# A change to a kernel

A Trainium2 kernel in Tile. Each change is traced through the code before it is run; then its result is given, and at the end why.

## The inputs

From the reference program:

~~~python
D_MODEL = 1024
BATCH = 1
SEQ = 1024
DEPTH = 2
N_EVEN = (DEPTH + 1) // 2
N_ODD = DEPTH // 2
RMS_EPS = 1e-6
GDN_HEADS = 4
GDN_DK = 128
GDN_DV = 128
GDN_QK_W = GDN_HEADS * GDN_DK
GDN_V_W = GDN_HEADS * GDN_DV
GDN_CONV = 4
GDN_CHUNK = 64
POOL_WINDOWS = (2, 4, 8, 16)
POOL_GROUPS = len(POOL_WINDOWS)
POOL_GROUP_W = 128
POOL_W = POOL_GROUPS * POOL_GROUP_W
EVEN_QKV = 2 * GDN_QK_W + GDN_V_W
EVEN_IN = EVEN_QKV + GDN_V_W + 2 * GDN_HEADS + POOL_W
EVEN_OUT = GDN_V_W + POOL_W
DIL_PATTERNS = ((128, 1), (512, 4), (2048, 16))
ATT_GROUPS = len(DIL_PATTERNS)
ATT_HEADS = 8
ATT_DH = 128
ATT_W = ATT_HEADS * ATT_DH
ODD_IN = ATT_GROUPS * 3 * ATT_W
ATT_BLOCK = 128
D_FF = 2816
FFN_CONV = 3
kernel_name = "hybrid_gdn_pool_dilated_alibi_convffn"
_drawn_inputs = setup_inputs
def setup_inputs(seed: int = 0) -> dict:
    key = jax.random.key(seed)
    ks = jax.random.split(key, 24)
    f32 = jnp.float32
    D = D_MODEL
    def nrm(k, shape, s):
        return jax.random.normal(k, shape, f32) * s
    dt = jnp.exp(jax.random.uniform(ks[10], (N_EVEN, GDN_HEADS), f32,
                                    math.log(1e-3), math.log(1e-1)))
    return {
        "x": nrm(ks[0], (BATCH, SEQ, D), 1.0),
        "c": nrm(ks[1], (BATCH, D), 1.0),
        "ada_w": nrm(ks[2], (DEPTH, D, 6 * D), 0.5 * D ** -0.5),
        "ada_b": nrm(ks[3], (DEPTH, 6 * D), 0.01),
        "norm_mix": 1.0 + nrm(ks[4], (DEPTH, D), 0.02),
        "norm_ffn": 1.0 + nrm(ks[5], (DEPTH, D), 0.02),
        "ev_w_in": nrm(ks[6], (N_EVEN, D, EVEN_IN), D ** -0.5),
        "ev_w_out": nrm(ks[7], (N_EVEN, EVEN_OUT, D), EVEN_OUT ** -0.5),
        "gdn_conv_w": nrm(ks[8], (N_EVEN, GDN_CONV, EVEN_QKV), GDN_CONV ** -0.5),
        "gdn_a_log": jnp.log(jax.random.uniform(ks[9], (N_EVEN, GDN_HEADS), f32, 1.0, 16.0)),
        "gdn_dt_bias": dt + jnp.log(-jnp.expm1(-dt)),
        "gdn_norm": 1.0 + nrm(ks[11], (N_EVEN, GDN_DV), 0.02),
        "pool_w": nrm(ks[12], (N_EVEN, POOL_GROUPS, POOL_GROUP_W, POOL_GROUP_W), POOL_GROUP_W ** -0.5),
        "pool_scale": 1.0 + nrm(ks[13], (N_EVEN, POOL_W), 0.1),
        "od_w_in": nrm(ks[14], (N_ODD, D, ODD_IN), D ** -0.5),
        "od_w_out": nrm(ks[15], (N_ODD, ATT_W, D), ATT_W ** -0.5),
        "att_q_norm": 1.0 + nrm(ks[16], (N_ODD, ATT_DH), 0.02),
        "att_k_norm": 1.0 + nrm(ks[17], (N_ODD, ATT_DH), 0.02),
        "ffn_w_up": nrm(ks[18], (DEPTH, D, 2 * D_FF), D ** -0.5),
        "ffn_conv_w": nrm(ks[19], (DEPTH, FFN_CONV, D_FF), FFN_CONV ** -0.5),
        "ffn_conv_b": nrm(ks[20], (DEPTH, D_FF), 0.01),
        "ffn_w_down": nrm(ks[21], (DEPTH, D_FF, D), D_FF ** -0.5),
    }
def setup_inputs(seed=0):
    import zlib
    import numpy as np
    out = dict(_drawn_inputs(seed))
    spreads = {}
    factors = {'ada_b': 3.697,
     'norm_mix': 8.0,
     'norm_ffn': 6.731,
     'gdn_a_log': 2.943,
     'gdn_norm': 8.0,
     'pool_scale': 2.89,
     'att_q_norm': 8.0,
     'att_k_norm': 8.0,
     'ffn_conv_b': 21.677}
    for name, (base, spread) in spreads.items():
        noise = np.random.default_rng([zlib.crc32(name.encode()), seed]).standard_normal(out[name].shape)
        drawn = base * np.exp(spread * noise) if base else spread * noise
        out[name] = jnp.asarray(drawn.astype(out[name].dtype))
    for name, factor in factors.items():
        out[name] = (out[name] * factor).astype(out[name].dtype)
    return out
~~~

## The kernel

This version passes the check below. Parts that the changes do not touch are left out, as marked.

~~~python
from contextlib import ExitStack
import concourse.bass as bass
import concourse.tile as tile
from concourse import mybir
from concourse.bass import ds
from concourse.masks import make_identity
from concourse._compat import with_exitstack
F32 = mybir.dt.float32
F32R = mybir.dt.float32r
I32 = mybir.dt.int32
AF = mybir.ActivationFunctionType
ALU = mybir.AluOpType
PSUM = bass.MemoryType.PSUM
DRAM = bass.MemoryType.DRAM
P = 128
T = 1024
D = 1024
KT = D // P
TT = T // P
HALF = 512
EPS = 1e-6
NH = 4
HA = 8
DFF = 2816
NJ = DFF // P
DILS = (1, 4, 16)
WINDOWS = (2, 4, 8, 16)
NEG = -1e30
@with_exitstack
def trunk(ctx, tc, x, c, ada_w, ada_b, norm_mix, norm_ffn, ev_w_in, ev_w_out, gdn_conv_w,
# ... lines 31 to 33 left out
    pool = lambda name, bufs=1, **kw: ctx.enter_context(tc.tile_pool(name=name, bufs=bufs, **kw))
    cst = pool("cst")
    pw = pool("pw")
# ... lines 37 to 42 left out
    def nm(s):
        n_ids[0] += 1
        return f"{s}_{n_ids[0]}"
    def tmp(tag, shape, bufs, dt=F32, pl=None):
        return (pl or pt).tile(list(shape), dt, tag=tag, name=nm(tag), bufs=bufs)
    def big(dt=F32, s="big"):
        return pb.tile([P, T], dt, tag="big", name=nm(s), bufs=24)
    def mm_ps():
        return psm.tile([P, T], F32, tag="mm", name=nm("mm"))
    def s_ps():
        return pss.tile([P, HALF], F32, tag="s", name=nm("sp"))
    def raw_tile():
        return pw.tile([P, HALF], F32, tag="raw", name=nm("raw"), bufs=4)
    def t2k():
        return tmp("t2k", [P, HALF], 8)
    HS = [slice(0, HALF), slice(HALF, T)]
    def blk4(t):
        return [t[:, u * P:(u + 1) * P] for u in range(4)]
    MM = 0.216
    def drain(gen):
        for _ in gen:
            pass
    def weave(chain, dense):
        for need in chain:
            if callable(need):
                while not need():
                    assert next(dense) is not None or need()
                continue
            t = 0.0
            while t < need:
                c = next(dense, None)
                if c is None:
                    break
                t += c
    back = []
    beat = [0]
    def bg(n):
        while n and back:
            if next(back[0], 0) == 0:
                back.pop(0)
            else:
                n -= 1
    def rsqrt(y, xv, scale, a):
        nc.vector.tensor_scalar(out=xv, in0=xv, scalar1=scale, scalar2=EPS, op0=ALU.mult, op1=ALU.add)
        yi = y.bitcast(I32)
        nc.vector.tensor_scalar(out=yi, in0=xv.bitcast(I32), scalar1=1, scalar2=-1,
                                op0=ALU.logical_shift_right, op1=ALU.bitwise_xor)
        nc.vector.tensor_scalar(out=yi, in0=yi, scalar1=0x5F3759E0, scalar2=None, op0=ALU.add)
        for _ in range(3):
            nc.vector.scalar_tensor_tensor(out=a, in0=y, scalar=-0.5, in1=xv, op0=ALU.mult, op1=ALU.mult)
            nc.vector.tensor_tensor(out=a, in0=a, in1=y, op=ALU.mult)
            nc.vector.scalar_tensor_tensor(out=y, in0=a, scalar=1.5, in1=y, op0=ALU.add, op1=ALU.mult)
    ident = cst.tile([P, P], F32, name="ident")
    make_identity(nc, ident)
    ones = cst.tile([P, P], F32, name="ones")
    nc.gpsimd.memset(ones, 1.0)
    GE = ALU.is_ge
    cols = cst.tile([P, 512], F32, name="cols")
    col_at = {}
    rows_wanted = [
        ("ada_b0", ada_b[0:1].rearrange("l (r p) -> (l r) p", p=P), 48),
        ("ada_b1", ada_b[1:2].rearrange("l (r p) -> (l r) p", p=P), 48),
        ("norm_mix", norm_mix.rearrange("l (r p) -> (l r) p", p=P), 16),
        ("norm_ffn", norm_ffn.rearrange("l (r p) -> (l r) p", p=P), 16),
        ("conv", gdn_conv_w[0].rearrange("k (r p) -> (k r) p", p=P), 48),
        ("pool_scale", pool_scale.rearrange("l (r p) -> (l r) p", p=P), 4),
        ("gdn_norm", gdn_norm, 1),
        ("att_q", att_q_norm, 1),
        ("att_k", att_k_norm, 1),
        ("fw0", ffn_conv_w[0].rearrange("k (r p) -> (k r) p", p=P), 66),
        ("fb0", ffn_conv_b[0:1].rearrange("l (r p) -> (l r) p", p=P), 22),
        ("fw1", ffn_conv_w[1].rearrange("k (r p) -> (k r) p", p=P), 66),
        ("fb1", ffn_conv_b[1:2].rearrange("l (r p) -> (l r) p", p=P), 22),
    ]
    def load_cols():
        groups, used = [[]], 0
        for it in rows_wanted:
            if used + it[2] > P:
                groups.append([])
                used = 0
            groups[-1].append(it)
            used += it[2]
        at = 0
        for g in groups:
            rt = t2k()[:, :P]
            n = sum(i[2] for i in g)
            r = 0
            for name, src, k in g:
                nc.sync.dma_start(rt[r:r + k, :], src)
                col_at[name] = at + r
                r += k
            ps = s_ps()
            nc.tensor.transpose(ps[:, :n], rt[:n, :], ident[:n, :n])
            nc.vector.tensor_copy(cols[:, at:at + n], ps[:, :n])
            at += n
    def colv(name, i, n=1):
        a = col_at[name] + i
        return cols[:, a:a + n]
    lo_eng = [nc.gpsimd]
    last_w = [None]
    def split(dst_hi, dst_lo, src, eng):
        nc.scalar.activation(dst_hi, src, AF.Copy)
        eng.tensor_tensor(out=dst_lo, in0=src, in1=dst_hi, op=ALU.subtract)
    def granule(src, shape=None):
        raw = raw_tile()
        last_w[0] = nc.sync.dma_start(raw if shape is None else raw.rearrange(shape[0], **shape[1]), src)
        hi = pw.tile([P, HALF], F32R, tag="whi", name=nm("whi"), bufs=9)
        lo = pw.tile([P, HALF], F32R, tag="wlo", name=nm("wlo"), bufs=9)
        split(hi, lo, raw, lo_eng[0])
        return hi, lo
    def unit_c(w, c0):
        blocks = []
        for g in range(0, KT, 4):
            hi, lo = granule(w[g * P:(g + 4) * P, c0:c0 + P].rearrange("(k p) c -> p k c", p=P),
                             ("p (k c) -> p k c", dict(k=4)))
            blocks += list(zip(blk4(hi), blk4(lo)))
        return blocks
    def mm3(ps, wb, mov, first, last):
        (wh, wl), (mh, ml) = wb, mov
        nc.tensor.matmul(ps, wh, mh, start=first, stop=False)
        nc.tensor.matmul(ps, wh, ml, start=False, stop=False)
        nc.tensor.matmul(ps, wl, mh, start=False, stop=last)
    def units(pss_, blocks, h, halves=(0, 1), ks=range(KT), half_outer=False):
        order = [(k, hf) for hf in halves for k in ks] if half_outer else [(k, hf) for k in ks for hf in halves]
        for k, hf in order:
            for ps, wb in zip(pss_, blocks):
                mm3(ps[:, HS[hf]], wb[k], (h[k][0][:, HS[hf]], h[k][1][:, HS[hf]]), k == 0, k == KT - 1)
                beat[0] += 1
                if beat[0] % 6 == 0:
                    bg(1)
                yield 3 * MM
    def update(rows, hid, gate, xt, order, wide=False, done=None):
        wb = []
        for r in rows:
            g = [granule(r[:, q * HALF:(q + 1) * HALF]) for q in range(2)]
            wb.append([(a, b) for hi, lo in g for a, b in zip(blk4(hi), blk4(lo))])
        n = len(rows)
        ps = None
        for o, hf in order:
            s = HS[hf]
            if wide:
                ps = mm_ps() if hf == 0 else ps
                p = ps[:, s]
            else:
                p = s_ps()
            for i in range(n):
                mm3(p, wb[i][o], hid[i][hf], i == 0, i == n - 1)
                if i < n - 1:
                    yield 3 * MM
            if not wide:
                nc.vector.scalar_tensor_tensor(out=xt[o][:, s], in0=p, scalar=gate[:, o:o + 1], in1=xt[o][:, s],
                                               op0=ALU.mult, op1=ALU.add)
            elif hf:
                nc.vector.scalar_tensor_tensor(out=xt[o], in0=ps, scalar=gate[:, o:o + 1], in1=xt[o],
                                               op0=ALU.mult, op1=ALU.add)
            if done:
                done(o, hf)
            beat[0] += 1
            if beat[0] % 6 == 0:
                bg(1)
            yield 3 * MM
    BY_TILE = [(o, hf) for o in range(KT) for hf in range(2)]
    BY_HALF = [[(o, hf) for o in range(KT)] for hf in range(2)]
    def row_blocks(w, ks):
        return [w[k * P:(k + 1) * P, :] for k in ks]
    cs = cst.tile([P, KT], F32, name="cs")
    mod = [cst.tile([P, 48], F32, name=f"mod{l}") for l in range(2)]
    def ada_steps(l, secs, raw_of):
        for s in secs:
            acc = tmp("ada_acc", [P, HALF], 2)
            for k in range(KT):
                raw = raw_of()
                nc.sync.dma_start(raw, ada_w[l].rearrange("(p k) n -> p k n", k=KT)[:, k, s * P:s * P + HALF])
                if k == 0:
                    nc.vector.tensor_scalar(out=acc, in0=raw, scalar1=cs[:, 0:1], scalar2=None, op0=ALU.mult)
                else:
                    nc.vector.scalar_tensor_tensor(out=acc, in0=raw, scalar=cs[:, k:k + 1], in1=acc,
                                                   op0=ALU.mult, op1=ALU.add)
                yield 1
            ps = s_ps()
            for j in range(4):
                nc.tensor.matmul(ps[:, j:j + 1], acc[:, j * P:(j + 1) * P], ones[:, 0:1], start=True, stop=True)
            nc.vector.tensor_tensor(out=mod[l][:, s:s + 4], in0=ps[:, :4], in1=colv(f"ada_b{l}", s, 4), op=ALU.add)
            yield 1
    def norm_vec(l, which):
        name, s = (("norm_mix", 0), ("norm_ffn", 24))[which]
        a = cst.tile([P, KT], F32, name=f"nA{l}{which}")
        nc.vector.scalar_tensor_tensor(out=a, in0=mod[l][:, s + 8:s + 16], scalar=1.0, in1=colv(name, l * 8, 8),
                                       op0=ALU.add, op1=ALU.mult)
        return a, mod[l][:, s:s + 8]
    def h_tiles():
        return [(big(F32R, "hh"), big(F32R, "hl")) for _ in range(KT)]
    def squares():
        acc = {}
        def add(xt, k, hf, eng=None):
            s = HS[hf]
            if hf not in acc:
                acc[hf] = t2k()
                nc.scalar.activation(acc[hf], xt[k][:, s], AF.Square)
            else:
                sq = t2k()
                nc.scalar.activation(sq, xt[k][:, s], AF.Square)
                (eng or nc.vector).tensor_tensor(out=acc[hf], in0=acc[hf], in1=sq, op=ALU.add)
        return acc, add
    def rstd_row(acc):
        ps = s_ps()
        for u, au in enumerate(blk4(acc)):
            nc.tensor.matmul(ps[:, u:u + 1], au, ones[:, 0:1], start=True, stop=True)
        sv, rs, sa = (tmp("rs", [P, 4], 6) for _ in range(3))
        nc.vector.tensor_copy(sv, ps[:, :4])
        rsqrt(rs, sv, 1.0 / D, sa)
        yield 4.5
        rstd = s_ps()
        for u, ru in enumerate(blk4(rstd)):
            nc.tensor.matmul(ru, rs[:, u:u + 1].to_broadcast([P, P]), ident, start=True, stop=True)
        return rstd
    def normed(xt, vec, h, hf, rstd, ks=range(KT)):
        a, b = vec
        s = HS[hf]
        for k in ks:
            t = t2k()
            nc.vector.tensor_tensor(out=t, in0=xt[k][:, s], in1=rstd, op=ALU.mult)
            nc.scalar.activation(t, t, AF.Identity, scale=a[:, k:k + 1], bias=b[:, k:k + 1])
            hh, hl = h[k]
            nc.vector.tensor_copy(hh[:, s], t)
            nc.gpsimd.tensor_tensor(out=hl[:, s], in0=t, in1=hh[:, s], op=ALU.subtract)
    def norm(xt, vec, h, hf, acc):
        yield 1.5
        rstd = yield from rstd_row(acc[hf])
        normed(xt, vec, h, hf, rstd)
        yield 2.5
    osp = dram.tile([8, P, T], F32, name="osp")
    osp2 = dram.tile([4, P, T], F32, name="osp2")
    osc = [dram.tile([T, HA, 130], F32, name=f"os{g}") for g in range(3)]
    xs = [dram.tile([KT, P, T], F32, name=f"xs{i}") for i in range(2)]
    def spill(d, xt):
        for k in range(KT):
            nc.sync.dma_start(d[k], xt[k])
    def reload(d):
        xt = [big(F32, "xr") for _ in range(KT)]
        for k in range(KT):
            nc.sync.dma_start(xt[k], d[k])
        return xt
    def edge(rows, hid, gate, xt, vec, h):
        acc, add = squares()
        tl = update(rows, hid, gate, xt, BY_HALF[0] + BY_HALF[1], done=lambda o, hf: add(xt, o, hf))
        for _ in range(len(rows) * KT):
            next(tl)
        weave(norm(xt, vec, h, 0, acc), tl)
        drain(tl)
        return acc
    def halves(hi, lo):
        return [(hi[:, s], lo[:, s]) for s in HS]
    def from_dram(d):
        src = big()
        nc.sync.dma_start(src, d)
        hi, lo = big(F32R, "oh"), big(F32R, "ol")
        split(hi, lo, src, nc.gpsimd)
        return halves(hi, lo)
    def even(h, pq, pk):
        w = ev_w_in[0]
        ready = set()
        qkv, zs, res = {}, {}, {}
        with tc.tile_pool(name="pe", bufs=1) as pe:
            def et(tag, bufs, shape=(P, HALF)):
                return tmp(tag, shape, bufs, pl=pe)
            def small(s, n=NH):
                return et(s, 1, (P, TT, n))
            def conv_silu(ps, r):
                t = big()
                o = big(F32, "qkv")
                nc.scalar.activation(t, ps, AF.Copy, scale=colv("conv", 36 + r))
                for i in (1, 2, 3):
                    nc.vector.scalar_tensor_tensor(out=t[:, i:], in0=ps[:, :T - i], scalar=colv("conv", (3 - i) * 12 + r),
                                                   in1=t[:, i:], op0=ALU.mult, op1=ALU.add)
                nc.scalar.activation(o, t, AF.Silu)
                return o
            def tri(name, op, base, cm, step):
                t = pe.tile([P, P], F32, name=name)
                nc.gpsimd.memset(t, 1.0)
                nc.gpsimd.affine_select(out=t, in_=t, compare_op=op, fill=0.0, base=base,
                                        pattern=[[step, P]], channel_multiplier=cm)
                return t
# ... lines 326 to 329 left out
            for b in (1, 2, 4, 8, 16, 32, 64):
                m = pe.tile([P, P], F32, name=f"m{b}")
                nc.gpsimd.memset(m, 0.0)
                v = m.rearrange("p (n t r) -> p n t r", t=2, r=b)
                n = P // (2 * b)
                if b == 1:
                    v = v[:, :, 1, :]
                    nc.gpsimd.memset(v, -1.0)
                    lims = [(0, -2, 1), (0, 2, -1)]
                else:
                    v = v[:, :, 0, :]
                    nc.gpsimd.memset(v, 1.0)
                    lims = [(-b, -2 * b, 1), (2 * b - 1, 2 * b, -1)]
                for base, step, cm in lims:
                    pat = [[step, n], [0, b]] if n > 1 else [[0, 1], [0, b]]
                    nc.gpsimd.affine_select(out=v, in_=v, compare_op=GE, fill=0.0, base=base,
                                            pattern=pat, channel_multiplier=cm)
                masks[b] = m
            cnt = pe.tile([P, 16], F32, name="cnt")
            for i in range(16):
                nc.gpsimd.memset(cnt[:, i:i + 1], float(i + 1))
            nc.vector.reciprocal(cnt, cnt)
            def b4(m):
                return m[:, None, :].to_broadcast([P, 4, P])
            def v4(t):
                return t.rearrange("p (u f) -> p u f", u=4)
            beta, gt, negc = small("beta"), small("gt"), small("negc")
            eg = et("eg", 1, (P, 3, TT, NH))
            rab = et("rab", 1, (P, KT, 8))
            nc.sync.dma_start(rab, w[:, 2048:2056].rearrange("(k p) c -> p k c", p=P))
            wab = big(F32R, "wab").rearrange("p (k c) -> p k c", k=KT)
            zero = t2k()
            nc.gpsimd.memset(zero, 0.0)
            for s in HS:
                nc.vector.tensor_copy(wab.rearrange("p k c -> p (k c)")[:, s], zero)
            nc.vector.tensor_copy(wab[:, :, 0:8], rab)
            nc.vector.tensor_tensor(out=wab[:, :, 8:16], in0=rab, in1=wab[:, :, 0:8], op=ALU.subtract)
            pr = et("pr", 1, (P, 2, NH))
            nc.sync.dma_start(pr[:, 0, :], gdn_dt_bias[0:1].to_broadcast([P, NH]))
            nc.sync.dma_start(pr[:, 1, :], gdn_a_log[0:1].to_broadcast([P, NH]))
            def gates():
                ps = mm_ps()
                for k in range(KT):
                    for hf in range(2):
                        nc.tensor.matmul(ps[:, HS[hf]], wab[:, k, :], h[k][0][:, HS[hf]], start=(k == 0), stop=False)
                        nc.tensor.matmul(ps[:, HS[hf]], wab[:, k, :], h[k][1][:, HS[hf]], start=False, stop=(k == KT - 1))
                        yield 2 * MM
                abT = big()
                nc.scalar.copy(abT[:16], ps[:16])
                def rest():
                    ps = s_ps()
                    for tt in range(TT):
                        nc.tensor.transpose(ps[:, tt * 16:(tt + 1) * 16], abT[:16, tt * P:(tt + 1) * P], ident[:16, :16])
                    ab2 = et("ab2", 1, (P, TT, 16))
                    nc.vector.tensor_copy(ab2.rearrange("p t c -> p (t c)"), ps[:, :P])
                    ab = small("ab", 8)
                    nc.vector.tensor_tensor(out=ab, in0=ab2[:, :, 0:8], in1=ab2[:, :, 8:16], op=ALU.add)
                    nc.scalar.activation(beta, ab[:, :, 0:4], AF.Exp, scale=-1.0)
                    nc.vector.tensor_scalar(out=beta, in0=beta, scalar1=1.0, scalar2=None, op0=ALU.add)
                    nc.vector.reciprocal(beta, beta)
                    y, u, sv, s2, acc = (small(n) for n in ("gy", "gu", "gs", "gs2", "gacc"))
                    nc.vector.tensor_tensor(out=y, in0=ab[:, :, 4:8], in1=pr[:, 0:1, :].to_broadcast([P, TT, NH]), op=ALU.add)
                    nc.scalar.activation(u, y, AF.Abs)
                    nc.scalar.activation(u, u, AF.Exp, scale=-1.0)
                    nc.vector.tensor_scalar(out=sv, in0=u, scalar1=2.0, scalar2=None, op0=ALU.add)
                    nc.vector.reciprocal(sv, sv)
                    nc.vector.tensor_tensor(out=sv, in0=u, in1=sv, op=ALU.mult)
                    nc.vector.tensor_tensor(out=s2, in0=sv, in1=sv, op=ALU.mult)
                    nc.vector.tensor_scalar(out=acc, in0=s2, scalar1=2.0 / 17, scalar2=2.0 / 15, op0=ALU.mult, op1=ALU.add)
                    for kk in (13, 11, 9, 7, 5, 3, 1):
                        nc.vector.tensor_tensor(out=acc, in0=acc, in1=s2, op=ALU.mult)
                        nc.vector.tensor_scalar(out=acc, in0=acc, scalar1=2.0 / kk, scalar2=None, op0=ALU.add)
                    nc.vector.tensor_tensor(out=acc, in0=acc, in1=sv, op=ALU.mult)
                    nc.vector.scalar_tensor_tensor(out=acc, in0=y, scalar=0.0, in1=acc, op0=ALU.max, op1=ALU.add)
                    nega = et("nega", 1, (P, 1, NH))
                    nc.scalar.activation(nega[:, 0, :], pr[:, 1, :], AF.Exp)
                    nc.vector.scalar_tensor_tensor(out=gt, in0=acc, scalar=-1.0, in1=nega.to_broadcast([P, TT, NH]),
                                                   op0=ALU.mult, op1=ALU.mult)
                def sums():
                    gflat = gt.rearrange("p t h -> p (t h)")
                    ps = s_ps()
                    for i, m in enumerate((u_incl, l_strict, ones)):
                        nc.tensor.matmul(ps[:, i * 32:(i + 1) * 32], m, gflat, start=True, stop=True)
                    nc.scalar.activation(eg.rearrange("p a t h -> p (a t h)"), ps[:, :96], AF.Exp)
                    nc.vector.tensor_scalar(out=negc, in0=eg[:, 0], scalar1=-1.0, scalar2=None, op0=ALU.mult)
                res["rest"], res["sums"] = rest, sums
# ... lines 416 to 420 left out
            def unit(c0):
                i = plan.index(c0)
                for c1 in plan[i:i + 2]:
                    if c1 not in fetched:
                        fetched[c1] = unit_c(w, c1)
                ps = mm_ps()
                yield from units([ps], [fetched[c0]], h)
                return ps
            def z_unit(hd):
                ps = yield from unit(1536 + hd * P)
                zs[hd] = big(F32, "z")
                nc.scalar.activation(zs[hd], ps, AF.Silu)
                ready.add(("z", hd))
            def pool_in(g, ps):
                win = WINDOWS[g]
                pin = big()
                nc.scalar.copy(pin, ps)
                cur, sh = pin, 1
                while sh < win:
                    nxt_ = big()
                    eng = nc.gpsimd if sh == 1 else nc.vector
                    eng.tensor_tensor(out=nxt_[:, sh:], in0=cur[:, sh:], in1=cur[:, :T - sh], op=ALU.add)
                    nc.scalar.copy(nxt_[:, :sh], cur[:, :sh])
                    cur = nxt_
                    sh *= 2
                m = big()
                nc.vector.scalar_tensor_tensor(out=m[:, win:], in0=cur[:, win:], scalar=1.0 / win, in1=pin[:, win:],
                                               op0=ALU.mult, op1=ALU.subtract)
                nc.vector.tensor_tensor(out=m[:, :win], in0=cur[:, :win], in1=cnt[:, :win], op=ALU.mult)
                nc.vector.tensor_tensor(out=m[:, :win], in0=m[:, :win], in1=pin[:, :win], op=ALU.subtract)
                return m
            def pool_map(g, m):
                wp = et("wp", 1, (P, P))
                nc.sync.dma_start(wp, pool_w[0, g])
                ob = big()
                for hf in range(2):
                    ps = s_ps()
                    nc.tensor.matmul(ps, wp, m[:, HS[hf]], start=True, stop=True)
                    nc.scalar.activation(ob[:, HS[hf]], ps, AF.Copy, scale=colv("pool_scale", g))
                return nc.sync.dma_start(osp[4 + g], ob)
            gate = mod[0][:, 16:24]
            def dense():
                q, k = conv_silu(pq, 0), conv_silu(pk, 4)
                yield from gates()
                ps = yield from unit(1024)
                qkv[0] = q, k, conv_silu(ps, 8)
                ready.add(("in", 0))
                for hd in range(1, NH):
                    while ("go", hd) not in ready:
                        yield None
                    ps = yield from unit(hd * P)
                    q = conv_silu(ps, hd)
                    ps = yield from unit(512 + hd * P)
                    k = conv_silu(ps, 4 + hd)
                    ps = yield from unit(1024 + hd * P)
                    qkv[hd] = q, k, conv_silu(ps, 8 + hd)
                    ready.add(("in", hd))
                    yield from z_unit(hd - 1)
                while ("go", NH) not in ready:
                    yield None
                yield from z_unit(NH - 1)
                m, dma = None, None
                for g in range(4):
                    ps = yield from unit(2056 + g * P)
                    if m is not None:
                        pool_map(g - 1, m)
                    m = pool_in(g, ps)
                with tc.issue_after(last_w[0].ins):
                    res["x"] = reload(xs[0])
                    o01 = [from_dram(osp[i]) for i in range(2)]
                upd = update(row_blocks(ev_w_out[0], (0, 1)), o01, gate, res["x"], BY_TILE, wide=True)
                for _ in range(8):
                    yield next(upd)
                pool_map(3, m)
                yield from upd
                for ks in ((4, 5), (6, 7)):
                    ob = [from_dram(osp[i]) for i in ks]
                    yield from update(row_blocks(ev_w_out[0], ks), ob, gate, res["x"], BY_TILE, wide=True)
            def head(hd):
                yield lambda: ("in", hd) in ready
                ready.add(("go", hd + 1))
                q, k, v = qkv[hd]
                zz, intra, kdec, vr = ([et("g2", 13) for _ in range(2)] for _ in range(4))
                o = big(F32, "o")
# ... lines 505 to 653 left out
                    nc.vector.scalar_tensor_tensor(out=z[:, HS[bt]], in0=ps, scalar=colv("gdn_norm", 0), in1=z[:, HS[bt]],
                                                   op0=ALU.mult, op1=ALU.mult)
# ... lines 656 to 664 left out
            def chains():
                yield lambda: ("in", 0) in ready
                res["rest"]()
                ready.add(("go", 1))
                yield 5.0
                res["sums"]()
                yield 1.0
                for hd in range(NH):
                    yield from head(hd)
            dn = dense()
            weave(chains(), dn)
            drain(dn)
            xt = res["x"]
            h2 = h_tiles()
            vec2 = norm_vec(0, 1)
            acc = edge(row_blocks(ev_w_out[0], (2, 3)), [res[2], res[3]], gate, xt, vec2, h2)
            return xt, h2, vec2, acc
    def ffn(l, xt, h, vec, acc, vec_next):
        gate = mod[l][:, 40:48]
        wu, wd = ffn_w_up[l], ffn_w_down[l]
        with tc.tile_pool(name=f"pf{l}", bufs=1) as pf:
            def act(gp, vp, j):
                t = tmp("ft", [P, T], 2, pl=pf)
                nc.scalar.activation(t, gp, AF.Identity, scale=colv(f"fw{l}", 44 + j), bias=colv(f"fb{l}", j))
                for i in (1, 2):
                    nc.vector.scalar_tensor_tensor(out=t[:, i:], in0=gp[:, :T - i], scalar=colv(f"fw{l}", (2 - i) * 22 + j),
                                                   in1=t[:, i:], op0=ALU.mult, op1=ALU.add)
                nc.scalar.activation(t, t, AF.Silu)
                nc.vector.tensor_tensor(out=t, in0=t, in1=vp, op=ALU.mult)
                hi = tmp("ph", [P, T], 4, F32R, pl=pf)
                lo = tmp("pl", [P, T], 4, F32R, pl=pf)
                split(hi, lo, t, nc.vector)
                return halves(hi, lo)
            def up(j):
                gp, vp = mm_ps(), mm_ps()
                if j == 0:
                    wb = [unit_c(wu, 0), unit_c(wu, DFF)]
                    g0 = units([gp, vp], wb, h, (0,))
                    weave(norm(xt, vec, h, 1, acc), g0)
                    drain(g0)
                    drain(units([gp, vp], wb, h, (1,)))
                else:
                    wb = [unit_c(wu, j * P), unit_c(wu, DFF + j * P)]
                    drain(units([gp], wb[:1], h))
                    drain(units([vp], wb[1:], h))
                return act(gp, vp, j)
            hid = {}
            for j in range(NJ):
                hid[j] = up(j)
                if j % 2 == 0 and j:
                    drain(update(row_blocks(wd, (j - 2, j - 1)), (hid[j - 2], hid[j - 1]), gate, xt, BY_TILE))
            last = row_blocks(wd, (NJ - 2, NJ - 1)), (hid[NJ - 2], hid[NJ - 1]), gate, xt
            if vec_next is None:
                return last_out(*last)
            bg(200)
            h2 = h_tiles()
            v = vec_next()
            acc = edge(*last, v, h2)
            return h2, v, acc
    def odd(xt, h, vec, acc):
        w = od_w_in[0]
        gate = mod[1][:, 16:24]
        ready, res, qks, vss = set(), {}, {}, {}
        spill(xs[1], xt)
        lo_eng[0] = nc.vector
        with tc.tile_pool(name="po", bufs=1) as po:
            def et(tag, bufs, shape=(P, HALF), dt=F32):
                return tmp(tag, shape, bufs, dt, pl=po)
            bm = po.tile([P, 3, P], F32, name="bm")
            bd = po.tile([P, P], F32, name="bd")
            rel = po.tile([P, P], F32, name="rel")
# ... lines 736 to 740 left out
            par = po.tile([P, 2], F32, name="par")
# ... lines 742 to 751 left out
            gq = po.tile([P, 1], F32, name="gq")
            nc.vector.scalar_tensor_tensor(out=gq, in0=colv("att_q", 0), scalar=float(P) ** -0.5, in1=colv("att_k", 0),
                                           op0=ALU.mult, op1=ALU.mult)
            def tok(t, g, blk):
                if g == 0:
                    return t[:, blk * P:(blk + 1) * P]
                if g == 1:
                    r, b = divmod(blk, 2)
                    return t.rearrange("p (l r) -> p r l", r=4)[:, r, b * P:(b + 1) * P]
                return t.rearrange("p (l r) -> p r l", r=8)[:, blk, :]
# ... lines 762 to 820 left out
            turn = []
            def run_turn(at):
                turn[0][0] -= at
                if turn[0][0] <= 0:
                    qk_turn(*turn.pop(0)[1:])
# ... lines 826 to 1036 left out
    def out_tile(xt, tt):
        xo = big(F32, "xo")
        for q in range(2):
            ps = s_ps()
            for k, d in enumerate(blk4(ps)):
                nc.tensor.transpose(d, xt[q * 4 + k][:, tt * P:(tt + 1) * P], ident)
            (nc.scalar.copy if q else nc.vector.tensor_copy)(xo[:, HS[q]], ps)
            nc.sync.dma_start(out[0, tt * P:(tt + 1) * P, HS[q]], xo[:, HS[q]])
            yield 0.6
    def last_out(rows, hid, gate, xt):
        wb = [[granule(r[:, q * HALF:(q + 1) * HALF]) for q in range(2)] for r in rows]
        wb = [[b for hi, lo in g for b in zip(blk4(hi), blk4(lo))] for g in wb]
        def quarter(q):
            s = slice(q * 256, (q + 1) * 256)
            ls = slice(q % 2 * 256, (q % 2 + 1) * 256)
            for o in range(KT):
                p = s_ps()[:, :256]
                for i in range(len(rows)):
                    mm3(p, wb[i][o], [t[:, ls] for t in hid[i][q // 2]], i == 0, i == len(rows) - 1)
                    yield 1.5 * MM
                nc.vector.scalar_tensor_tensor(out=xt[o][:, s], in0=p, scalar=gate[:, o:o + 1], in1=xt[o][:, s],
                                               op0=ALU.mult, op1=ALU.add)
        dn = quarter(0)
        drain(dn)
        for q in range(1, 5):
            dn = quarter(q) if q < 4 else iter(())
            def chain():
                yield 1.2
                for tt in (2 * q - 2, 2 * q - 1):
                    yield from out_tile(xt, tt)
            weave(chain(), dn)
            drain(dn)
    xt = [big(F32, "x") for _ in range(KT)]
    h = h_tiles()
    vec = cst.tile([P, KT], F32, name="nA00"), mod[0][:, 0:8]
    pq, pk = mm_ps(), mm_ps()
    with tc.tile_pool(name="px", bufs=1) as px:
        nc.sync.dma_start(cs, c[0:1].rearrange("o (p k) -> (o p) k", k=KT))
        xrs = []
        def load_x(hf):
            for t in range(hf * 4, hf * 4 + 4):
                xrs.append(tmp("xload", [P, D], 4, pl=px))
                nc.sync.dma_start(xrs[t], x[0, t * P:(t + 1) * P, :])
        load_x(0)
        nc.scalar.activation(cs, cs, AF.Silu)
        acc, add = squares()
        def turn_x(hf):
            xr = xrs[hf * 4:hf * 4 + 4]
            for k in range(KT):
                ps = s_ps()
                for d, r in zip(blk4(ps), xr):
                    nc.tensor.transpose(d, r[:, k * P:(k + 1) * P], ident)
                nc.scalar.copy(xt[k][:, HS[hf]], ps)
                add(xt, k, hf, nc.gpsimd)
        def scale_col(q):
            cq = slice(q * 4, q * 4 + 4)
            nc.vector.scalar_tensor_tensor(out=vec[0][:, cq], in0=mod[0][:, 8 + q * 4:12 + q * 4], scalar=1.0,
                                           in1=colv("norm_mix", q * 4, 4), op0=ALU.add, op1=ALU.mult)
        def finish(gen):
            while True:
                try:
                    next(gen)
                except StopIteration as e:
                    return e.value
        ada_raw = lambda: tmp("ada_raw", [P, HALF], 12, pl=px)
        turn_x(0)
        load_cols()
        drain(ada_steps(0, (8,), ada_raw))
        rstd0 = finish(rstd_row(acc[0]))
        drain(ada_steps(0, (0,), ada_raw))
        scale_col(0)
        load_x(1)
        first = [unit_c(ev_w_in[0], 0), unit_c(ev_w_in[0], 512)]
        normed(xt, vec, h, 0, rstd0, range(4))
        turn_x(1)
        rstd1 = finish(rstd_row(acc[1]))
        drain(units([pq, pk], first, h, (0,), range(4)))
        normed(xt, vec, h, 1, rstd1, range(4))
        drain(units([pq, pk], first, h, (1,), range(4)))
        drain(ada_steps(0, (12, 4), ada_raw))
        scale_col(1)
        spill(xs[0], xt)
        for hf, r in ((0, rstd0), (1, rstd1)):
            normed(xt, vec, h, hf, r, range(4, KT))
        drain(units([pq, pk], first, h, (0, 1), range(4, KT), True))
    back.append(ada_steps(0, range(16, 48, 4), raw_tile))
    back.append(ada_steps(1, range(0, 48, 4), raw_tile))
    def stop(xt):
        for tt in range(TT):
            drain(out_tile(xt, tt))
    xt, h, vec, acc = even(h, pq, pk)
    if stage == 1:
        return stop(xt)
    h, vec, acc = ffn(0, xt, h, vec, acc, lambda: norm_vec(1, 0))
    if stage == 2:
        return stop(xt)
    xt, h, vec, acc = odd(xt, h, vec, acc)
    if stage == 3:
        return stop(xt)
    ffn(1, xt, h, vec, acc, None)
_INS = ['x', 'c', 'ada_w', 'ada_b', 'norm_mix', 'norm_ffn', 'ev_w_in', 'ev_w_out', 'gdn_conv_w',
        'gdn_a_log', 'gdn_dt_bias', 'gdn_norm', 'pool_w', 'pool_scale', 'od_w_in', 'od_w_out',
        'att_q_norm', 'att_k_norm', 'ffn_w_up', 'ffn_conv_w', 'ffn_conv_b', 'ffn_w_down']
_OUTS = [((1, T, D), 'float32')]
def kernel(**inputs):
# ... lines 1142 to 1148 left out
    for name in _INS:
        a = _np.ascontiguousarray(inputs[name])
        arrays[f"in_{name}_dram"] = a
        args.append(nc.dram_tensor(f"in_{name}_dram", a.shape, _mybir.dt.from_np(a.dtype), kind="ExternalInput").ap())
    for i, (shape, dtype) in enumerate(_OUTS):
        dt = _mybir.dt.from_np(_np.dtype(dtype))
        args.append(nc.dram_tensor(f"out_{i}_dram", shape, dt, kind="ExternalOutput").ap())
# ... lines 1156 to 1160 left out
~~~

## The check

Each version is built for the chip and then run in the instruction-level simulator with its race detector on. The run must end, and the outputs must be finite and agree with the reference within bounds. A version can fail by a data race, a semaphore race, a deadlock, NaN or inf, wrong values, a read of memory that it has not written, or a refusal by the build. The simulator fills memory that was never written with NaN and refuses most reads of bytes that still belong to an earlier tile. Tile gives a tile its slot at its first write; tiles of one tag take their slots in the order in which the code first writes them, while other ready work may be reordered; a deadlock over slots is found when the kernel is built. The race detector takes semaphore waits and drains, with what follows from them, as order. Queue order serves between TensorE's matmuls and transposes, except in the row-tile case below; on another engine it does not order a compute instruction's write after an earlier compute instruction's read, whatever the distance. It also counts as data races, when nothing orders them, two engines on one PSUM bank and 32-partition quadrant, reads included; two matmuls from different row tiles of one tiling mode into one bank and quadrant; and two Pool instructions in which different Q7 cores both read or both write the same 16 partitions, the cores being counted from each operand's start partition. A wait on an engine's compute instruction covers its earlier compute instructions. Most reads of SBUF or PSUM bytes last written under another tensor's name are refused, padding included.

## Change 1, to the kernel above

~~~diff
--- before.py
+++ after.py
@@ -99,42 +99,30 @@
     GE = ALU.is_ge
     cols = cst.tile([P, 512], F32, name="cols")
     col_at = {}
-    rows_wanted = [
-        ("ada_b0", ada_b[0:1].rearrange("l (r p) -> (l r) p", p=P), 48),
-        ("ada_b1", ada_b[1:2].rearrange("l (r p) -> (l r) p", p=P), 48),
-        ("norm_mix", norm_mix.rearrange("l (r p) -> (l r) p", p=P), 16),
-        ("norm_ffn", norm_ffn.rearrange("l (r p) -> (l r) p", p=P), 16),
-        ("conv", gdn_conv_w[0].rearrange("k (r p) -> (k r) p", p=P), 48),
-        ("pool_scale", pool_scale.rearrange("l (r p) -> (l r) p", p=P), 4),
-        ("gdn_norm", gdn_norm, 1),
-        ("att_q", att_q_norm, 1),
-        ("att_k", att_k_norm, 1),
-        ("fw0", ffn_conv_w[0].rearrange("k (r p) -> (k r) p", p=P), 66),
-        ("fb0", ffn_conv_b[0:1].rearrange("l (r p) -> (l r) p", p=P), 22),
-        ("fw1", ffn_conv_w[1].rearrange("k (r p) -> (k r) p", p=P), 66),
-        ("fb1", ffn_conv_b[1:2].rearrange("l (r p) -> (l r) p", p=P), 22),
+    col_end = [0]
+    def vec_rows(v):
+        return v.rearrange("l (r p) -> (l r) p", p=P)
+    cols_first = [("ada_b0", vec_rows(ada_b[0:1]), 48), ("norm_mix", vec_rows(norm_mix), 16)]
+    cols_rest = [
+        [("conv", vec_rows(gdn_conv_w[0]), 48), ("ada_b1", vec_rows(ada_b[1:2]), 48), ("norm_ffn", vec_rows(norm_ffn), 16),
+         ("pool_scale", vec_rows(pool_scale), 4), ("gdn_norm", gdn_norm, 1), ("att_q", att_q_norm, 1), ("att_k", att_k_norm, 1)],
+        [("fw0", vec_rows(ffn_conv_w[0]), 66), ("fb0", vec_rows(ffn_conv_b[0:1]), 22), ("fb1", vec_rows(ffn_conv_b[1:2]), 22)],
+        [("fw1", vec_rows(ffn_conv_w[1]), 66)],
     ]
-    def load_cols():
-        groups, used = [[]], 0
-        for it in rows_wanted:
-            if used + it[2] > P:
-                groups.append([])
-                used = 0
-            groups[-1].append(it)
-            used += it[2]
-        at = 0
-        for g in groups:
-            rt = t2k()[:, :P]
-            n = sum(i[2] for i in g)
-            r = 0
-            for name, src, k in g:
-                nc.sync.dma_start(rt[r:r + k, :], src)
-                col_at[name] = at + r
-                r += k
+    def load_cols(group, rt, queue):
+        n = sum(i[2] for i in group)
+        r = 0
+        for name, src, k in group:
+            queue.dma_start(rt[r:r + k, :], src)
+            col_at[name] = col_end[0] + r
+            r += k
+        at = col_end[0]
+        col_end[0] += n
+        def turn():
             ps = s_ps()
             nc.tensor.transpose(ps[:, :n], rt[:n, :], ident[:n, :n])
             nc.vector.tensor_copy(cols[:, at:at + n], ps[:, :n])
-            at += n
+        return turn
     def colv(name, i, n=1):
         a = col_at[name] + i
         return cols[:, a:a + n]
@@ -299,8 +287,12 @@
         hi, lo = big(F32R, "oh"), big(F32R, "ol")
         split(hi, lo, src, nc.gpsimd)
         return halves(hi, lo)
-    def even(h, pq, pk):
+    def even():
         w = ev_w_in[0]
+        xt = [big(F32, "x") for _ in range(KT)]
+        h = h_tiles()
+        vec = cst.tile([P, KT], F32, name="nA00"), mod[0][:, 0:8]
+        pq, pk = mm_ps(), mm_ps()
         ready = set()
         qkv, zs, res = {}, {}, {}
         with tc.tile_pool(name="pe", bufs=1) as pe:
@@ -308,15 +300,16 @@
                 return tmp(tag, shape, bufs, pl=pe)
             def small(s, n=NH):
                 return et(s, 1, (P, TT, n))
-            def conv_silu(ps, r):
-                t = big()
-                o = big(F32, "qkv")
-                nc.scalar.activation(t, ps, AF.Copy, scale=colv("conv", 36 + r))
-                for i in (1, 2, 3):
-                    nc.vector.scalar_tensor_tensor(out=t[:, i:], in0=ps[:, :T - i], scalar=colv("conv", (3 - i) * 12 + r),
-                                                   in1=t[:, i:], op0=ALU.mult, op1=ALU.add)
-                nc.scalar.activation(o, t, AF.Silu)
-                return o
+            xrs = {}
+            def load_x(hf):
+                for t in range(hf * 4, hf * 4 + 4):
+                    for q in range(2):
+                        xrs[t, q] = et("g2", 13)
+                        nc.sync.dma_start(xrs[t, q], x[0, t * P:(t + 1) * P, HS[q]])
+            nc.sync.dma_start(cs, c[0:1].rearrange("o (p k) -> (o p) k", k=KT))
+            load_x(0)
+            turn_first = load_cols(cols_first, t2k()[:, :P], nc.scalar)
+            nc.scalar.activation(cs, cs, AF.Silu)
             def tri(name, op, base, cm, step):
                 t = pe.tile([P, P], F32, name=name)
                 nc.gpsimd.memset(t, 1.0)
@@ -349,6 +342,61 @@
             for i in range(16):
                 nc.gpsimd.memset(cnt[:, i:i + 1], float(i + 1))
             nc.vector.reciprocal(cnt, cnt)
+            acc, add = squares()
+            def turn_x(hf):
+                for k in range(KT):
+                    ps = s_ps()
+                    for u, d in enumerate(blk4(ps)):
+                        r = xrs[hf * 4 + u, k // 4]
+                        nc.tensor.transpose(d, r[:, k % 4 * P:(k % 4 + 1) * P], ident)
+                    (nc.vector.tensor_copy if k % 2 else nc.scalar.copy)(xt[k][:, HS[hf]], ps)
+                    add(xt, k, hf, nc.gpsimd)
+            def scale_col(q):
+                cq = slice(q * 4, q * 4 + 4)
+                nc.vector.scalar_tensor_tensor(out=vec[0][:, cq], in0=mod[0][:, 8 + q * 4:12 + q * 4], scalar=1.0,
+                                               in1=colv("norm_mix", q * 4, 4), op0=ALU.add, op1=ALU.mult)
+            def finish(gen):
+                while True:
+                    try:
+                        next(gen)
+                    except StopIteration as e:
+                        return e.value
+            n_raw = [0]
+            def ada_raw():
+                n_raw[0] += 1
+                return tmp(("whi", "wlo")[n_raw[0] % 2], [P, HALF], 9, pl=pw)
+            turn_x(0)
+            turn_first()
+            drain(ada_steps(0, (8,), ada_raw))
+            rstd0 = finish(rstd_row(acc[0]))
+            drain(ada_steps(0, (0,), ada_raw))
+            scale_col(0)
+            first = [unit_c(w, 0), unit_c(w, 512)]
+            load_x(1)
+            normed(xt, vec, h, 0, rstd0, range(4))
+            turn_x(1)
+            drain(units([pq, pk], first, h, (0,), range(4)))
+            rstd1 = finish(rstd_row(acc[1]))
+            normed(xt, vec, h, 1, rstd1, range(4))
+            drain(ada_steps(0, (12, 4), ada_raw))
+            scale_col(1)
+            drain(units([pq, pk], first, h, (1,), range(4)))
+            for hf, r in ((0, rstd0), (1, rstd1)):
+                normed(xt, vec, h, hf, r, range(4, KT))
+            turns = [load_cols(g, t2k()[:, :P], nc.sync) for g in cols_rest]
+            spill(xs[0], xt)
+            for f in turns:
+                f()
+            drain(units([pq, pk], first, h, (0, 1), range(4, KT), True))
+            def conv_silu(ps, r):
+                t = big()
+                o = big(F32, "qkv")
+                nc.scalar.activation(t, ps, AF.Copy, scale=colv("conv", 36 + r))
+                for i in (1, 2, 3):
+                    nc.vector.scalar_tensor_tensor(out=t[:, i:], in0=ps[:, :T - i], scalar=colv("conv", (3 - i) * 12 + r),
+                                                   in1=t[:, i:], op0=ALU.mult, op1=ALU.add)
+                nc.scalar.activation(o, t, AF.Silu)
+                return o
             def b4(m):
                 return m[:, None, :].to_broadcast([P, 4, P])
             def v4(t):
@@ -368,14 +416,15 @@
             nc.sync.dma_start(pr[:, 0, :], gdn_dt_bias[0:1].to_broadcast([P, NH]))
             nc.sync.dma_start(pr[:, 1, :], gdn_a_log[0:1].to_broadcast([P, NH]))
             def gates():
-                ps = mm_ps()
+                ps = [s_ps(), s_ps()]
                 for k in range(KT):
                     for hf in range(2):
-                        nc.tensor.matmul(ps[:, HS[hf]], wab[:, k, :], h[k][0][:, HS[hf]], start=(k == 0), stop=False)
-                        nc.tensor.matmul(ps[:, HS[hf]], wab[:, k, :], h[k][1][:, HS[hf]], start=False, stop=(k == KT - 1))
+                        nc.tensor.matmul(ps[hf], wab[:, k, :], h[k][0][:, HS[hf]], start=(k == 0), stop=False)
+                        nc.tensor.matmul(ps[hf], wab[:, k, :], h[k][1][:, HS[hf]], start=False, stop=(k == KT - 1))
                         yield 2 * MM
                 abT = big()
-                nc.scalar.copy(abT[:16], ps[:16])
+                for hf in range(2):
+                    nc.scalar.copy(abT[:16, HS[hf]], ps[hf][:16])
                 def rest():
                     ps = s_ps()
                     for tt in range(TT):
@@ -465,6 +514,8 @@
                 ps = yield from unit(1024)
                 qkv[0] = q, k, conv_silu(ps, 8)
                 ready.add(("in", 0))
+                back.append(ada_steps(0, range(16, 48, 4), raw_tile))
+                back.append(ada_steps(1, range(0, 48, 4), raw_tile))
                 for hd in range(1, NH):
                     while ("go", hd) not in ready:
                         yield None
@@ -1066,65 +1117,10 @@
                     yield from out_tile(xt, tt)
             weave(chain(), dn)
             drain(dn)
-    xt = [big(F32, "x") for _ in range(KT)]
-    h = h_tiles()
-    vec = cst.tile([P, KT], F32, name="nA00"), mod[0][:, 0:8]
-    pq, pk = mm_ps(), mm_ps()
-    with tc.tile_pool(name="px", bufs=1) as px:
-        nc.sync.dma_start(cs, c[0:1].rearrange("o (p k) -> (o p) k", k=KT))
-        xrs = []
-        def load_x(hf):
-            for t in range(hf * 4, hf * 4 + 4):
-                xrs.append(tmp("xload", [P, D], 4, pl=px))
-                nc.sync.dma_start(xrs[t], x[0, t * P:(t + 1) * P, :])
-        load_x(0)
-        nc.scalar.activation(cs, cs, AF.Silu)
-        acc, add = squares()
-        def turn_x(hf):
-            xr = xrs[hf * 4:hf * 4 + 4]
-            for k in range(KT):
-                ps = s_ps()
-                for d, r in zip(blk4(ps), xr):
-                    nc.tensor.transpose(d, r[:, k * P:(k + 1) * P], ident)
-                nc.scalar.copy(xt[k][:, HS[hf]], ps)
-                add(xt, k, hf, nc.gpsimd)
-        def scale_col(q):
-            cq = slice(q * 4, q * 4 + 4)
-            nc.vector.scalar_tensor_tensor(out=vec[0][:, cq], in0=mod[0][:, 8 + q * 4:12 + q * 4], scalar=1.0,
-                                           in1=colv("norm_mix", q * 4, 4), op0=ALU.add, op1=ALU.mult)
-        def finish(gen):
-            while True:
-                try:
-                    next(gen)
-                except StopIteration as e:
-                    return e.value
-        ada_raw = lambda: tmp("ada_raw", [P, HALF], 12, pl=px)
-        turn_x(0)
-        load_cols()
-        drain(ada_steps(0, (8,), ada_raw))
-        rstd0 = finish(rstd_row(acc[0]))
-        drain(ada_steps(0, (0,), ada_raw))
-        scale_col(0)
-        load_x(1)
-        first = [unit_c(ev_w_in[0], 0), unit_c(ev_w_in[0], 512)]
-        normed(xt, vec, h, 0, rstd0, range(4))
-        turn_x(1)
-        rstd1 = finish(rstd_row(acc[1]))
-        drain(units([pq, pk], first, h, (0,), range(4)))
-        normed(xt, vec, h, 1, rstd1, range(4))
-        drain(units([pq, pk], first, h, (1,), range(4)))
-        drain(ada_steps(0, (12, 4), ada_raw))
-        scale_col(1)
-        spill(xs[0], xt)
-        for hf, r in ((0, rstd0), (1, rstd1)):
-            normed(xt, vec, h, hf, r, range(4, KT))
-        drain(units([pq, pk], first, h, (0, 1), range(4, KT), True))
-    back.append(ada_steps(0, range(16, 48, 4), raw_tile))
-    back.append(ada_steps(1, range(0, 48, 4), raw_tile))
     def stop(xt):
         for tt in range(TT):
             drain(out_tile(xt, tt))
-    xt, h, vec, acc = even(h, pq, pk)
+    xt, h, vec, acc = even()
     if stage == 1:
         return stop(xt)
     h, vec, acc = ffn(0, xt, h, vec, acc, lambda: norm_vec(1, 0))
~~~

### Trace

1. Hunks in order.
 - Column vectors: four groups instead of a greedy packing. Touches `cols`, `col_at`, `t2k` rows, one `s_ps` per group, and the scalar or sync DMA queue.
 - `even()` now creates `xt`, `h`, `vec`, `pq`, `pk` (tag "big", two "mm" tiles).
 - `load_x` writes half tiles in tag "g2" (13) of `pe`. `cs` and the first columns load there too.
 - Prologue moves in: `turn_x`, `scale_col`, `finish`. `ada_raw` takes tags "whi"/"wlo" (9 each). The last three column groups load late. `conv_silu` moves down.
 - `gates` uses two "s" tiles instead of one "mm" tile.
 - The two `back.append` lines move to after `ready.add(("in", 0))`.
 - The old prologue and pool `px` go.

2. Columns. Group sizes are 48+16=64, then 48+48+16+4+1+1+1=119, then 66+22+22=110, then 66. Each is at most 128 partitions, and the total of 359 fits 512 columns. `norm_mix` sits at 48..63 and `conv` at 64..111. Is any column read before its `turn()`? `ada_steps(0, (8,))` and `scale_col` read `ada_b0` and `norm_mix` after `turn_first()`. `conv_silu` is first called in `dense`, after `for f in turns: f()`. The names are registered when each load is issued. Transposing `rt[:n]` reads exactly the rows that were loaded. Closed by those calls.

3. `t2k` has 8 slots. One is held by the first `rt` and one by `acc[0]`, while the seven `sq` tiles turn over as their adds finish. Later three `rt` tiles are held, after the `normed` temporaries. No tile waits for a later write of its own tag.

4. "g2": `load_x(0)` writes 8 tiles and `load_x(1)` writes 8 more, 16 against 13 slots. The ninth to thirteenth take free slots. The last three need releases from `turn_x(0)`, which precedes them and depends on nothing later. `r = xrs[hf * 4 + u, k // 4]` with columns `k % 4 * P`: k=0 gives the left half, column 0; k=7 gives the right half, columns 384..511. Correct. `head` takes "g2" after every reader of these.

5. "whi"/"wlo": sections 8 and 0 make 16 raws, 8 per tag. The two `unit_c` calls then make 4 granules, 4 per tag, each held until the last `units` that reads it. That leaves 5 per tag for the 8 raws per tag of sections 12 and 4, each freed by its vector operation. F32 and F32R have equal size, and each tile is fully written before it is read. No cycle appears.

6. "big": `xt` takes 8 and `h` takes 16, which is 24 of 24. The next, `wab`, waits for an `xt` release. The last `xt` readers are `normed` and `spill`, both earlier in the code. Closed.

7. `gates`: `ps[0]` and `ps[1]` are separate [P, 512] tiles, one 2 KiB bank each. Does the second start clear the first's bits? The Trainium skill's PSUM page says that the clearing covers the whole bank that holds the output, on the quadrants that the matmul writes, so of two open groups in one bank and quadrant the second's start would break the first; here there are two banks. `abT[:16, HS[hf]]` covers both halves before the transposes in `rest`. The two `rstd` tiles have finished by then. The size of pool `pss` is not printed, but `turn_x` and the others hold no more of it than before.

8. Names: `x`, `c` and `cs` come from the enclosing function. In `even`, `acc` is rebound only at its end, and `rest` has its own. `nc.scalar.dma_start` is a legal issuer. `pe` gains no tag, and `px` goes, so space does not grow.

9. `back` starts later. Does every `mod` section still arrive before its reader? `bg(1)` runs only when `beat[0] % 6 == 0`, and `if next(back[0], 0) == 0` advances one generator step. `ada_steps` yields 8 times in its k loop. The write `nc.vector.tensor_tensor(out=mod[l][:, s:s + 4], ...)` comes in the ninth step. Sections 16, 20, 24, 28, 32, 36 therefore write at ticks 9, 18, 27, 36, 45 and 54.

10. Beats before the append. The first `units` calls have two PSUM tiles: 4·2=8, 4·2=8, and 2·4·2=16, total 32. `unit(1024)` has 8·2=16, reaching 48. `gates` increments nothing. At beat 48 `back` is still empty, so nothing ticks; the append follows.

11. Beats after it, until `drain(dn)` ends. For hd=1..3 there are q, k, v and one z unit, 12 units. Then come one last z and four pool units, so 17·16 = 272. Three wide updates have 16 `(o, hf)` pairs each, 48. The sum is 320, and the final beat is 368. The multiples of 6 from 54 to 366 number (366−54)/6+1 = 53.

12. Readers. `gate = mod[0][:, 16:24]` needs tick 18. That comes at beat 54+17·6=156, while the first output update starts after beat 48+272=320, so it is safe. `vec2 = norm_vec(0, 1)` comes right after `drain(dn)` and before `edge`. It has s=24, so it reads `mod[l][:, s + 8:s + 16]`, columns 32..39, and returns 24..31. Columns 36..39 belong to section 36, written at tick 54. Only 53 ticks have run; the 53rd is that section's k=7 accumulation. The write is not yet in the program when the read is emitted.

13. The old placement checked the same way: appended at beat 32, it also ticked at 36, 42 and 48. That gave 56 ticks, two more than needed. The count therefore agrees with the passing version, and moving the append past `unit(1024)` removes exactly three ticks.

14. Could another call advance `back` earlier? `bg(200)` stands in `ffn`, after `even` returns. The printed `weave`, `drain`, `gates`, `rest` and `sums` do not call `bg`. The left-out part of `head` (lines 505 to 653) and lines 656 to 664 cannot be checked, so that remains an uncertainty.

15. Consequence. Tile can order a read only after writes emitted before it; the section 36 write becomes a later write over an earlier read. `mod0` is a tile of its own in `cst`, and nothing printed writes those four columns earlier, so they hold the NaN fill. `nA01` columns 4..7 become NaN. `normed` uses them as `scale=a[:, k:k + 1]` for k=4..7, so `h2` blocks 4..7 become NaN, and then the whole of FFN 0.

16. Weighing. The prologue's slots, banks and columns close. The fault is the missing 54th background step before `norm_vec(0, 1)`, which holds on every schedule because it is fixed by trace order. It could be named as a read of unwritten memory. Since the tile itself is live and partly written, the likelier first report is NaN from the vector operation. The forecast is NaN; the residual doubt is a background call in the unprinted lines of `head`.

Verdict before the run: it produces NaN or inf (chance of passing: 10 in 100).

### Result

The version read memory that it had not written, or went out of bounds.

~~~text
RuntimeError: Attempt to read data for sbuf tensor mod0_84 (id: 10) accessed memory that's partially uninitialized
~~~

## Trying a fix

Trace step 12 found this fault. The message's `mod0_84` is the tile `mod[0]`, and "partially uninitialized" fits its columns 36..39: `norm_vec(0, 1)` is emitted after 53 background steps, while the write of section 36 is step 54.

~~~diff
--- before.py
+++ after.py
@@ -512,9 +512,9 @@
                 q, k = conv_silu(pq, 0), conv_silu(pk, 4)
                 yield from gates()
+                back.append(ada_steps(0, range(16, 48, 4), raw_tile))
+                back.append(ada_steps(1, range(0, 48, 4), raw_tile))
                 ps = yield from unit(1024)
                 qkv[0] = q, k, conv_silu(ps, 8)
                 ready.add(("in", 0))
-                back.append(ada_steps(0, range(16, 48, 4), raw_tile))
-                back.append(ada_steps(1, range(0, 48, 4), raw_tile))
                 for hd in range(1, NH):
                     while ("go", hd) not in ready:
~~~

With the appends before `unit(1024)`, beats 36, 42 and 48 advance the generator again, giving 56 steps before `norm_vec(0, 1)` against the 54 needed. No beat falls in `gates`, so later sections also keep the passing version's schedule. The three extra steps use the four "raw" slots and `ada_acc`, all turned over by ready vector operations, and open no PSUM tile. The remaining risk is a race or wrong value that the refused read hid; a pass is likely. Chance of passing: 88 in 100.

The patched version passed the check.

The pass confirms that the three steps at beats 36, 42 and 48 supply the missing write; the patched version was not run on a chip. It cures the fault by trace order and gives up only the delay of the background past `unit(1024)`. Not all of the slots named above are turned over by vector operations: an `ada_acc` tile is freed by the matmuls that read it, and a granule's "raw" tile by the copy on `nc.scalar` and the subtraction on `lo_eng[0]`. The build found no deadlock over them. The pacing still rests on a count, two steps spare before `norm_vec(0, 1)`. By the printed calls, the first FFN update has 75 steps behind it, and section 44 needs 72. Running the background up to the needed section before each reader would remove the dependence on the count in both places.

## Why change 1 failed

The rule comes from the code and the message: Tile orders a read only after writes already traced, and the simulator refuses most reads of unwritten bytes, this vector read among them. Before the change, the earlier start of the background generators protected these lines, by a margin that nothing in the code enforces.

A chip's results would be harmed: the code makes it scale blocks 4..7 by values computed from leftover SBUF bytes (not run).

The trace in hindsight. The forecast was right about the cause but not about how it shows: NaN was forecast, and the run was refused at the read. Steps 9 to 13 decided it, and their counts hold.

Steps 15 and 16 misjudge one point: "the likelier first report is NaN from the vector operation". The stated check refuses a read of memory the version has not written, and a partly written tile was refused just so; the NaN in `h2` was never reached.

Step 14's doubt over the unprinted lines of `head` is settled as far as this read goes: no call there supplied the missing step. Step 7 leaned on the unprinted size of `pss`; the patched version keeps those tiles and passed.

To carry over. When a change moves where a counter-paced background generator is queued, or alters the beats that pace it, count the steps left before each reader of its results and compare them with the step at which each needed section is written.
